# A change to a kernel

A Trainium2 kernel in raw Bass. Each change is traced through the code before it is run; then its result is given, and at the end why.

## The inputs

From the reference program:

~~~python
D_MODEL = 1024
BATCH = 1
SEQ = 256
DEPTH = 2
N_MIXERS = 2
N_HEADS = 16
HEAD_DIM = D_MODEL // N_HEADS
BLOCK_Q = 128
POOL_WINDOWS = (2, 4, 8, 16)
N_POOL_GROUPS = len(POOL_WINDOWS)
POOL_GROUP = D_MODEL // N_POOL_GROUPS
D_FF = 2816
PLE_DIM = 256
EPS = 1e-6
N_MIXERS_2 = 3
HEAD_DIM_2 = 64
N_HEADS_2 = D_MODEL // HEAD_DIM_2
D_FF_2 = 4 * D_MODEL
ROPE_THETA = 10000.0
NORM_EPS = 1e-6
NEG_INF = -1e30
NSA_KV_GROUPS = 4
NSA_CMP_LEN = 32
NSA_CMP_STRIDE = 16
NSA_CMP_HIDDEN = 4 * HEAD_DIM_2
NSA_SEL_LEN = 64
NSA_TOP_N = 16
NSA_WINDOW = 512
NSA_SEL_QBLOCK = 32
NSA_FORCE_BONUS = 1000.0
FOX_QBLOCK = 128
SWA_KV_HEADS = 2
SWA_WINDOW = 128
BAND_QBLOCK = 128
N_LAYERS_A = len(range(0, DEPTH, N_MIXERS_2))
N_LAYERS_B = len(range(1, DEPTH, N_MIXERS_2))
N_LAYERS_C = len(range(2, DEPTH, N_MIXERS_2))
_drawn_inputs = setup_inputs
def setup_inputs(seed=0):
    out = dict(first_inputs(seed))
    for name, value in second_inputs(seed + 1).items():
        if name != "x":
            out[name + "_2"] = value
    return out
def setup_inputs(seed=0):
    import zlib
    import numpy as np
    out = dict(_drawn_inputs(seed))
    spreads = {}
    factors = {'q_norm': 4.208, 'k_norm': 4.619, 'norm_ple': 5.321}
    for name, (base, spread) in spreads.items():
        noise = np.random.default_rng([zlib.crc32(name.encode()), seed]).standard_normal(out[name].shape)
        drawn = base * np.exp(spread * noise) if base else spread * noise
        out[name] = jnp.asarray(drawn.astype(out[name].dtype))
    for name, factor in factors.items():
        out[name] = (out[name] * factor).astype(out[name].dtype)
    return out
~~~

## The kernel

This version passes the check below. Parts that the changes do not touch are left out, as marked.

~~~python
from contextlib import ExitStack
import numpy as np
import concourse.bass as bass
from concourse import mybir
P = 128
TOKENS, DM = 256, 1024
TT = TOKENS // P
KC = DM // P
HEADS, DH = 16, 64
PAIRS = HEADS // 2
SLOT_HEAD = (0, 2, 1, 3)
PAIRED_HALVES = [(0, False), (2, True), (3, True), (1, False), (2, False), (0, True), (3, False), (1, True)]
GROUPS = 4
HG = HEADS // GROUPS
PLE = 256
D_FF, D_MLP = 2816, 4096
# ... lines 17 to 25 stand in the diff
NCMP = (TOKENS - CMP_LEN) // CMP_STRIDE + 1
NWIN = GROUPS * NCMP
WINP = 64
CPAD = 32
# ... lines 30 to 35 left out
MLP_TURN, MLP_TURNS = 6, 2
FFN_U = 3 * FFN_BLOCKS
MLP_U = 2 * MLP_BLOCKS
STAGES = [
# ... lines 40 to 61 left out
ACT_AT = 10240
NSA_EXP, NSA_TURNED = 0, 1536
NSA_WIN = 3072
NSA_K, NSA_V = NSA_WIN, NSA_WIN + 960
NSA_DUP = 9216
# ... lines 67 to 83 left out
        self.sem = ctx.enter_context(nc.semaphore(name))
        self.free = free
        self.seen = {}
    def due(self, who, step=1, turn=None):
        v = self.seen.get(who, 0 if who == "pe" else self.free) + step
        self.seen[who] = v
        if turn is not None:
            v = v + turn.i * turn.each[self]
        return self.sem, v
class Turn:
    def __init__(self, i, each, units):
        self.i, self.each, self.units = i, each, units
def network_kernel(nc, stream, x_in, consts_in, cols_in, p_in, count_in, table_in, out):
    f32, f32r = mybir.dt.float32, mybir.dt.float32r
    ALU, ACT, AX = mybir.AluOpType, mybir.ActivationFunctionType, mybir.AxisListType
    stages = STAGES
    starts, units_total = [], 0
    norm_of, norms_total = [], 0
    for kind, n in stages:
        starts.append(units_total)
        units_total += n
        norm_of.append(norms_total)
        norms_total += 1
    ctx = ExitStack()
    with ctx:
        def sb(name, cols, dt=f32):
            return ctx.enter_context(nc.sbuf_tensor(name, [P, cols], dt))
        cols = sb("cols", NCOLS)
        stat = sb("stat", 160)
        sb("before_hid", 16)
        hid = sb("hid", 2 * HID + P + MOVE, f32r)
# ... lines 115 to 121 stand in the diff
        sil = sb("sil", TT * 512)
        spare = sb("spare", 512)
        def hid_of(s):
            hi, lo = HID_MOVE.get(s, (0, 0))
# ... lines 126 to 134 stand in the diff
        def bank(b, a=0, n=512):
            return ps[:, b * 512 + a:b * 512 + a + n]
        def at(off, n):
            return arena[:, off:off + n]
        def f(ap):
            return ap.bitcast(f32)
        NST = [(at(0, 1024), at(3584, 512)), (at(ACT_AT, 1024), at(KT + 512, 512))]
        LOGS = sil[:, 0:1024], spare[:, 0:512]
# ... lines 143 to 151 left out
        HIDK, HIDV = at(NSA_WIN + 768, 256), at(ACT_AT, 1024)
# ... lines 153 to 179 left out
        def chunk(t, c, n=1):
            return t[:, c * TOKENS:(c + n) * TOKENS]
        def pool_u(hid, h, half, tok, a, n):
            return hid[:, tok * 512 + a:tok * 512 + a + n] if half == 0 else h[:, DM + tok * 512 + a:DM + tok * 512 + a + n]
        def pooled_chunk(hid, h, g, c, n=1):
            return chunk(h, 2 * g + c, n) if g < 2 else chunk(hid, 2 * (g - 2) + c, n)
        def heads_chunk(hid, h, k, n=1):
# ... lines 187 to 195 left out
        def lhs(t, c, tok):
            return t[:, c * TOKENS + tok * P:c * TOKENS + (tok + 1) * P]
        def unit_cols(t, u, a, n):
            s = (u % RING) * UNIT
            return t[:, s + a:s + a + n]
        ident = K("ident")
        var, rstd = stat[:, 0:TT], stat[:, 4:4 + TT]
# ... lines 203 to 208 left out
        def S(name, free=0):
            return Signal(nc, ctx, name, free)
# ... lines 211 to 214 left out
        hi_done, lo_done, unit_used = S("hi_done"), S("lo_done"), S("unit_used")
        x_ready, normed, squares_ready = S("x_ready"), S("normed"), S("squares_ready")
        copied_act, copied_dve, turned = S("copied_act"), S("copied_dve"), S("turned")
        post_rstd, rows_copied = S("post_rstd"), S("rows_copied")
        squares_added, sums_full = S("squares_added"), S("sums_full")
# ... lines 220 to 226 stand in the diff
        p_hi_done, p_ready, sg_ready = S("p_hi_done"), S("p_ready"), S("sg_ready")
        u_hi_done, pool_full, pooled = S("u_hi_done"), S("pool_full"), S("pooled")
        sq_ready, ssq_ready, rstdq_ready, qn_ready = S("sq_ready"), S("ssq_ready"), S("rstdq_ready"), S("qn_ready")
# ... lines 230 to 255 left out
        def _(sp):
# ... lines 257 to 277 left out
            for b in range(4):
                sp.wait_ge(x_ready.sem, KC * (len(stages) - 1) + 2 * b + 2)
# ... lines 280 to 282 left out
        def _(pe):
            me = "pe"
            def unit_ready(u, t=None):
                pe.wait_ge(lo_done.sem, u + 1 + (t.i * t.units if t else 0))
            def three(dst, a_hi, a_lo, b_hi, b_lo, start, stop, begun=None):
                mm = nc.tensor.matmul(dst, a_hi, b_hi, start=start, stop=False, skip_group_check=True)
                if begun:
                    mm.then_inc(begun.sem, 1)
                nc.tensor.matmul(dst, a_hi, b_lo, start=False, stop=False, skip_group_check=True)
                return nc.tensor.matmul(dst, a_lo, b_hi, start=False, stop=stop, skip_group_check=True)
            def columns(us, fresh=False, mid={}, own=None, before={}):
                per = KC // len(us)
                b0 = 2 * (blocks_done[me] % 3)
# ... lines 296 to 301 left out
                for k in range(KC):
# ... lines 303 to 307 left out
                    if fresh:
                        pe.wait_ge(*hT_ready.due(me))
# ... lines 310 to 319 left out
            def tile3(dst, u, a, b_hi, b_lo, start, stop):
                return three(dst, unit_cols(w_hi, u, a, P), unit_cols(w_lo, u, a, P), b_hi, b_lo, start, stop)
            def half(b0, m):
                return bank(b0 + m // 2, (m % 2) * TOKENS, TOKENS)
            def up(us, b0, tiles, full, fresh, t=None, mid={}, h=(hT_hi, hT_lo)):
                per = KC // len(us)
                for k in range(KC):
                    if k in mid:
                        mid[k]()
                    u = us[k // per]
                    if k % per == 0:
                        unit_ready(u, t)
                    if fresh:
                        pe.wait_ge(*hT_ready.due(me))
                    for m in range(tiles):
                        mm = tile3(half(b0, m), u, ((k % per) * tiles + m) * P, chunk(h[0], k), chunk(h[1], k),
                                   k == 0 and m % 2 == 0, k == KC - 1)
                        if full and (k, m) == (KC - 1, 1):
                            mm.then_inc(full.sem, 1)
                    if k % per == per - 1:
                        mm.then_inc(unit_used.sem, 1)
            def project(u):
                pe.wait_ge(*hT_ready.due(me, GROUPS))
# ... lines 343 to 367 left out
            def turn_rows():
                for tok, copied in enumerate((copied_act, copied_dve)):
                    pe.wait_ge(*rows_copied.due(me))
                    pe.wait_ge(*copied.due(me))
                    for c in range(KC):
                        mm = nc.tensor.matmul(turned_bank(c)[:, tok * P:(tok + 1) * P], at(tok * DM + c * P, P), ROOTS[tok],
                                              start=True, stop=True, skip_group_check=True)
# ... lines 375 to 381 stand in the diff
                    mm = nc.tensor.matmul(bank(b, TOKENS + tok * P, P), rstd[:, tok:tok + 1].broadcast_to((P, P)), ident, start=True, stop=True, skip_group_check=True)
                mm.then_inc(rstd_full.sem, 1)
            def sums(s):
                if s:
                    pe.wait_ge(x_ready.sem, KC * s)
                else:
                    pe.wait_ge(const_in.sem, 16)
                squares_ready.due(me, 4)
                pe.wait_ge(*squares_added.due(me))
                for tok in range(TT):
                    mm = nc.tensor.matmul(bank(7, tok * P, P), at(SQUARES + tok * P, P), K("ones").broadcast_to((P, P)), start=tok == 0, stop=True, skip_group_check=True)
                mm.then_inc(sums_full.sem, 1)
            def down(s, u, h, first, last, t=None, mid={}):
                high, rest = hid_of(s)
                unit_ready(u, t)
                pe.wait_ge(*hid_split.due(me, turn=t))
                for b in range(4):
                    if b in mid:
                        mid[b]()
                    for c in range(HC):
                        for m in (2 * b, 2 * b + 1):
                            mm = tile3(half(4, m), u, c * DM + m * P, chunk(high, h + c), chunk(rest, h + c),
                                       first and c == 0 and m % 2 == 0, last and c == HC - 1)
                    if b == 3:
                        mm.then_inc(unit_used.sem, 1)
                    elif last:
                        mm.then_inc(acc_full.sem, 1)
# ... lines 409 to 417 left out
            def down_rows(u, h, first, t=None):
                unit_ready(u, t)
                pe.wait_ge(*hid_split.due(me, turn=t))
                down_tiles(u, h, range(4), first)
            def down_rows_last(u, h):
                for i in range(2):
                    unit_ready(u + i)
                    pe.wait_ge(*hid_split.due(me))
                    down_tiles(u + i, h[i], (0, 2), last=i == 1)
# ... lines 427 to 437 stand in the diff
                            else:
                                pe.wait_ge(*piece_lo.due(me))
                        elif k % 4 == 0:
# ... lines 441 to 475 stand in the diff
                for k in range(KC):
                    if k == 0:
                        unit_ready(u0 + 1)
                    pe.wait_ge(*hT_ready.due(me))
                    for j in range(2):
                        for m in range(2):
                            mm = tile3(half(j, m), u0 + j, (2 * k + m) * P, chunk(h[0], k), chunk(h[1], k), k == 0 and m == 0, k == KC - 1)
                        if k == KC - 1:
                            mm.then_inc(unit_used.sem, 1)
                sums(s)
                up([u0 + 2], 2, 2, None, False, mid={3: lambda: spread(7)}, h=h)
# ... lines 487 to 498 left out
            def columns_t(us, fresh=False, mid={}):
                b0 = 2 * (blocks_done[me] % 3)
                blocks_done[me] += 1
                for tok in range(TT):
                    pe.wait_ge(*proj_free[tok].due(me))
# ... lines 504 to 509 left out
            def stick(s, u0):
# ... lines 511 to 543 left out
                def first_after():
                    for tok in range(TT):
                        pe.wait_ge(proj_free[tok].sem, 7)
                    after(0)
                def weighted(g):
                    pe.wait_ge(w_ready.sem, g + 1)
                    if g >= 2:
                        pe.wait_ge(hT_ready.sem, heads_before + g - 1)
                    wA, wB = LOGW[g]
                    for pair in range(HG // 2):
                        for tile in range(TT):
                            for j in (2 * pair, 2 * pair + 1):
# ... lines 556 to 558 left out
                                if tile == 0:
                                    nc.tensor.matmul(ps[r:r + DH, o:o + 256], v, wA[:, s * 256:(s + 1) * 256], start=True, stop=False, skip_group_check=True)
                                else:
                                    mm = nc.tensor.matmul(ps[r:r + DH, o + P:o + 256], v, wB[:, s * P:(s + 1) * P], start=False, stop=True, skip_group_check=True)
                    mm.then_inc(hT_full.sem, 1)
                def output(ks, ms):
                    for k in ks:
                        pe.wait_ge(hT_ready.sem, heads_before + k // 2 + 1)
                        for m in ms:
# ... lines 568 to 574 stand in the diff
                            elif k == KC - 1 and m % 2 == 1:
                                mm.then_inc(acc_full.sem, 1)
                def second_scores():
                    pe.wait_ge(tr_act.sem, 4)
                    scores(1)
                def free_scores():
                    for tok in range(TT):
                        pe.wait_ge(proj_free[tok].sem, 6)
                    scores(0)
                columns([u0, u0 + 1], fresh=True)
                sums(s)
# ... lines 586 to 590 left out
                for tok in range(TT):
                    pe.wait_ge(proj_free[tok].sem, 4)
# ... lines 593 to 599 left out
                columns([u0 + 10, u0 + 11], mid={2: lambda: scores(2), 4: lambda: after(1), 5: lambda: scores(3)}, own=STICK_BANKS[5], before={tok: (proj_free[tok].sem, 8) for tok in range(TT)})
                after(2)
                for tok in range(TT):
                    pe.wait_ge(proj_free[tok].sem, 9)
# ... lines 604 to 613 left out
                pe.wait_ge(hT_ready.sem, heads_before + 3)
# ... lines 615 to 617 left out
            def fox(s, u0):
# ... lines 619 to 641 left out
                def logits_and_first():
                    for k in range(KC):
                        if k == 0:
                            unit_ready(u0 + 1)
                        pe.wait_ge(*hT_ready.due(me))
# ... lines 647 to 744 left out
            def nsa(s, u0):
# ... lines 746 to 912 left out
                for k in range(KC):
# ... lines 914 to 917 left out
                    pe.wait_ge(*hT_ready.due(me))
# ... lines 919 to 974 left out
            def pool(s, u0):
                columns([u0, u0 + 1], fresh=True)
                sums(s)
                rstd_ready.due(me)
# ... lines 979 to 981 left out
                for tok in range(TT):
                    proj_free[tok].due("pe_u", 6)
                for c in range(KC):
                    if c % 4 == 0:
                        for tok in range(TT):
                            pe.wait_ge(*proj_free[tok].due("pe_u"))
# ... lines 988 to 995 stand in the diff
                        mm.then_inc(pool_full.sem, 1)
                ug = u0 + 5
                unit_ready(ug)
                for g in range(4):
# ... lines 1000 to 1011 stand in the diff
                for m in range(KC):
                    for c in range(2):
                        mm = tile3(half(4, m), u0 + 4, c * DM + m * P, chunk(hid_hi, c), chunk(hid_lo, c),
# ... lines 1015 to 1017 left out
            for s, ((kind, _), u0) in enumerate(zip(stages, starts)):
                {"ffn": ffn, "mlp": mlp, "stick": stick, "ple": ple, "pool": pool, "nsa": nsa, "fox": fox}[kind](s, u0)
                if kind in POST:
                    turn_rows()
        @block.scalar
        def _(act):
            me = "act"
            def split_to(n, t=None):
                n = min(n, units_total)
                while split[me] < n:
                    u = split[me]
                    split[me] += 1
                    more = t.i * t.units if t else 0
                    act.wait_ge(raw_in[u % RAW].sem, 16 * (u // RAW + 1) + (t.i * (16 * t.units // RAW) if t else 0))
                    if u >= RING:
                        act.wait_ge(unit_used.sem, u - RING + 1 + more)
                    r = u % RAW
                    nc.scalar.activation(unit_cols(w_hi, u, 0, UNIT), raw[:, r * UNIT:(r + 1) * UNIT], ACT.Copy).then_inc(hi_done.sem, 1)
# ... lines 1036 to 1047 left out
            def prepare(s):
                if s and stages[s - 1][0] == "ple":
                    act.wait_ge(unit_used.sem, starts[s] - 1)
                for b in range(4):
                    for c in (2 * b, 2 * b + 1):
# ... lines 1053 to 1057 left out
                        nc.scalar.activation(chunk(hT_of(s)[0], c), xs(c), ACT.Copy, scale=C("gains", s * KC + c, 1)).then_inc(hT_hi_done.sem, 1)
# ... lines 1059 to 1062 left out
            def norm_rows(end, ahead, kind):
                split_to(end + ahead)
                for b in (0, 2, 1, 3):
# ... lines 1066 to 1068 left out
                        act.wait_ge(unit_used.sem, end)
                    nc.scalar.activation(at(SQUARES + b * 512, 512), out_of(kind, b), ACT.Square, accum_out=row_squares[:, b:b + 1]).then_inc(squares_ready.sem, 1)
                    if b == 2:
                        act.wait_ge(*post_rstd.due(me))
# ... lines 1073 to 1110 stand in the diff
                    act.wait_ge(unit_used.sem, used + more)
                    nc.scalar.activation(sil[:, 0:512], bank(j % 3), ACT.Relu).then_inc(silu_done.sem, 1)
                    split_to(ahead - 1, t)
                    act.wait_ge(*hid_ready.due(me, turn=t))
                    if free is not None:
                        act.wait_ge(unit_used.sem, free + more)
                    nc.scalar.activation(chunk(hid_hi, j % 2 * HC, HC), at(ACT_AT, 512), ACT.Copy).then_inc(hid_hi_done.sem, 1)
                    split_to(ahead, t)
                one(0, u0 + 1, u0 + 6)
                one(1, u0 + 2, u0 + 7)
                one(2, u0 + 3, u0 + 8, free=u0 + 4)
                u = u0 + 4
                with act.Fori(0, MLP_TURNS) as i:
                    t = Turn(i, {hid_ready: MLP_TURN}, 2 * MLP_TURN)
                    for b in range(MLP_TURN):
                        one(3 + b, u + 2 * b + 1, u + 2 * b + 6, t, u + 2 * b + 2)
                hid_ready.due(me, MLP_TURN * (MLP_TURNS - 1))
                split[me] += 2 * MLP_TURN * (MLP_TURNS - 1)
                u += 2 * MLP_TURN * MLP_TURNS
                one(MLP_BLOCKS - 1, u + 1, u + 6, free=u + 2)
            def evacuate(dst, parts=1, own=None):
                act.wait_ge(*proj_full.due(me))
                src = bank(2 * (blocks_done[me] % 3) if own is None else own[0])
                blocks_done[me] += 1
# ... lines 1135 to 1141 stand in the diff
                        act.wait_ge(*proj_free[tok].due(me))
                    nc.scalar.activation(at(ACT_AT, DM), at(off, DM), ACT.Square).then_inc(sq_ready.sem, 1)
                def queries(i):
                    for half in range(2):
                        act.wait_ge(*qk_full.due(me))
                        nc.scalar.activation(at(i * DM + QT + half * 512, 512), bank(6 - 3 * i + half), ACT.Copy, scale=q_gain8).then_inc(tr_act.sem, 1)
                def copy(n):
                    act.wait_ge(*z_full.due(me))
                    nc.scalar.activation(LOGW[n][0], ps[:, 3 * 512:5 * 512], ACT.Copy)
                    nc.scalar.activation(LOGW[n][1], bank(5), ACT.Copy).then_inc(z_used.sem, 1)
# ... lines 1152 to 1166 left out
                act.wait_ge(rstd_ready.sem, norm_of[s] + 1)
# ... lines 1168 to 1271 left out
            def nsa(s, u0):
                def copy_duplicates(kv):
                    for b in range(2):
                        act.wait_ge(*dup_full.due(me))
                        src = bank(4 + b).rearrange("p (g t) -> p g t", g=2)
                        dst = at(NSA_DUP + kv * 1024 + b * 512, 512).rearrange("p (g t) -> p g t", g=2)
# ... lines 1278 to 1308 left out
                def scale(n):
# ... lines 1310 to 1426 left out
                scale(19)
# ... lines 1428 to 1430 left out
            def pool(s, u0):
                act.wait_ge(rstd_ready.sem, norm_of[s] + 1)
                for b in range(2):
                    b0 = 2 * (blocks_done[me] % 3)
                    blocks_done[me] += 1
                    act.wait_ge(*proj_full.due(me))
# ... lines 1437 to 1448 stand in the diff
                nc.scalar.preload_act_table(ACT.Sigmoid)
                for q in range(4):
                    act.wait_ge(*scaled.due(me))
# ... lines 1452 to 1454 left out
            nc.scalar.preload_act_table(ACT.Silu)
            act.wait_ge(cols_in_done.sem, 16)
            nc.scalar.activation(q_gain8, C("q_gain"), ACT.Copy, scale=QSCALE).then_inc(proj_free[0].sem, 3)
            for s, ((kind, n), u0) in enumerate(zip(stages, starts)):
                if kind == "ple":
                    act.wait_ge(*row_in.due(me, 16))
                    act.wait_ge(unit_used.sem, u0 - 1)
                    nc.scalar.activation(chunk(hid_hi, 0, 2), at(9216, 512), ACT.Copy).then_inc(p_hi_done.sem, 1)
# ... lines 1463 to 1476 left out
        def _(dve):
            me = "dve"
            def split_to(n, t=None):
                n = min(n, units_total)
                while split[me] < n:
                    u = split[me]
                    split[me] += 1
                    dve.wait_ge(hi_done.sem, u + 1 + (t.i * t.units if t else 0))
                    r = u % RAW
                    nc.vector.tensor_tensor(unit_cols(w_lo, u, 0, UNIT), raw[:, r * UNIT:(r + 1) * UNIT], f(unit_cols(w_hi, u, 0, UNIT)),
                                            ALU.subtract).then_inc(lo_done.sem, 1)
# ... lines 1488 to 1503 left out
            def low(s, first, n=2):
                for c in range(first, first + n):
                    dve.wait_ge(*hT_hi_done.due(me))
                    nc.vector.scalar_tensor_tensor(chunk(hT_of(s)[1], c), xs(c), C("gains", s * KC + c, 1), f(chunk(hT_of(s)[0], c)), ALU.mult, ALU.subtract).then_inc(hT_ready.sem, 1)
# ... lines 1508 to 1513 left out
            def mean_square(b):
                dve.wait_ge(*sums_full.due(me))
                nc.vector.tensor_scalar(var, ps[:, b * 512:b * 512 + TT * P:P], 1.0 / DM, EPS, ALU.mult, ALU.add).then_inc(var_ready.sem, 1)
            def take_rstd(b):
                dve.wait_ge(*rstd_full.due(me))
                nc.vector.tensor_copy(R, bank(b, TOKENS, TOKENS)).then_inc(rstd_read.sem, 1)
                dve.wait_ge(*rstd_read.due(me))
# ... lines 1521 to 1523 left out
                return ap.rearrange("p (c t) -> p c t", t=TOKENS)
            def times_rstd(dst, src, scale=None):
                if scale is None:
# ... lines 1527 to 1557 stand in the diff
                        one(2 + b, u + 3 * b, t)
                for sig, n in each.items():
                    sig.due(me, n * 3)
# ... lines 1561 to 1568 stand in the diff
                    dve.wait_ge(*silu_done.due(me, turn=t))
                    times_rstd(second, sil[:, 0:512]).then_inc(second_scaled.sem, 1)
                    dve.wait_ge(*second_scaled.due(me, turn=t))
                    if j:
                        dve.wait_ge(*hid_split.due(me, turn=t))
                    nc.vector.tensor_tensor(at(ACT_AT, 512), second, second, ALU.mult).then_inc(hid_ready.sem, 1)
                    split_to(ahead - 1, t)
                    dve.wait_ge(*hid_hi_done.due(me, turn=t))
                    h = j % 2 * HC
                    nc.vector.tensor_tensor(chunk(hid_lo, h, HC), at(ACT_AT, 512), f(chunk(hid_hi, h, HC)), ALU.subtract).then_inc(hid_split.sem, 1)
                    split_to(ahead, t)
# ... lines 1580 to 1586 left out
                each = {silu_done: MLP_TURN, second_scaled: MLP_TURN, hid_hi_done: MLP_TURN, hid_split: MLP_TURN}
# ... lines 1588 to 1597 left out
            def add_to_x(s, kind, end, post):
                more = s + 1 < len(stages)
                if kind in POST:
                    split_to(end + (2 if kind == "nsa" else 3))
                    given = 4 * (s + 1 + post)
                    for tok in range(TT):
# ... lines 1604 to 1607 left out
                        nc.vector.scalar_tensor_tensor(var[:, tok:tok + 1], row_squares[:, tok + 2:tok + 3], 1.0 / DM, half_var[:, tok:tok + 1],
                                                       ALU.mult, ALU.add).then_inc(var_ready.sem, 1)
                        nc.vector.tensor_copy(rows_of_out(tok + 2), out_of(kind, tok + 2)).then_inc(rows_copied.sem, 1)
# ... lines 1611 to 1614 left out
                    nc.vector.tensor_scalar(ROOTS[1], ident, rstd[:, 1:2], None, ALU.mult).then_inc(copied_dve.sem, 1)
                    def add(c):
                        if c % 2 == 0:
                            dve.wait_ge(*turned.due(me))
                        nc.vector.scalar_tensor_tensor(xs(c), turned_bank(c), C("post_gains", post * KC + c, 1), xs(c),
                                                       ALU.mult, ALU.add).then_inc(x_ready.sem, 1)
# ... lines 1621 to 1650 left out
            def evacuate(dst, done, parts=1, own=None):
# ... lines 1652 to 1656 left out
                nc.vector.tensor_scalar(dst, src, rstd[:, 1:2], None, ALU.mult).then_inc(proj_free[1].sem, 1)
            def evacuate_t(dsts, done, scale=None):
                b0 = 2 * (blocks_done[me] % 3)
                blocks_done[me] += 1
                dve.wait_ge(*proj_full.due(me))
                times_rstd(dsts[0], bank(b0), scale).then_inc(proj_free[0].sem, 1)
                dve.wait_ge(unit_used.sem, done)
# ... lines 1664 to 1670 stand in the diff
                        dve.wait_ge(*qk_full.due(me))
                        nc.vector.tensor_scalar(at(i * DM + KT + half * 512, 512), bank(b + half), C("k_gain"), None, ALU.mult).then_inc(tr_dve.sem, 1)
                def head_sums():
                    dve.wait_ge(*sq_ready.due(me))
                    nc.vector.tensor_reduce(ssq, at(ACT_AT, DM).rearrange("p (a d) -> p a d", d=DH), AX.X, ALU.add).then_inc(ssq_ready.sem, 1)
                def normed_heads(off):
                    rows = at(off, DM).rearrange("p (a d) -> p a d", d=DH)
                    dve.wait_ge(*rstdq_ready.due(me))
                    nc.vector.tensor_tensor(rows, rows, rstdq.unsqueeze(2).broadcast_to((P, HEADS, DH)), ALU.mult).then_inc(qn_ready.sem, 1)
# ... lines 1680 to 1697 left out
                dve.wait_ge(rstd_ready.sem, norm_of[s] + 1)
# ... lines 1699 to 1741 left out
            def fox(s, u0):
                def columns_taken(i):
                    g, part = divmod(i, 3)
                    dve.wait_ge(unit_used.sem, u0 + 2 + i)
                    times_rstd(at((QT, KT)[part] + g * 512, 512), bank(4 + i % 4 if i else 1), None if part else QSCALE).then_inc(qk_taken.sem, 1)
# ... lines 1747 to 1815 left out
            def nsa(s, u0):
# ... lines 1817 to 1829 left out
                def windows(kv):
# ... lines 1831 to 1834 left out
                    dst = at(NSA_WIN + kv * 16 * NWIN, 16 * NWIN).rearrange("p (j g b) -> p j g b", j=hf, g=GROUPS)
# ... lines 1836 to 1841 left out
                def maxima(n):
# ... lines 1843 to 1845 left out
                    if br == "cmp":
                        S = exps(n)[0][:, 0:256]
# ... lines 1848 to 1913 left out
                def hidden_values():
                    dve.wait_ge(*hid_cmp.due(me))
                    dve.wait_ge(*zeros_ready.due(me, 2))
                    for fc in range(2):
                        dst = HIDV[:, fc * 512:(fc + 1) * 512].rearrange("p (g r c) -> p g r c", g=GROUPS, r=HG)
# ... lines 1919 to 2053 left out
            def pool(s, u0):
                mean_square(7)
                proj_full.due(me, 2)
                dve.wait_ge(rstd_ready.sem, norm_of[s] + 1)
                for b in range(2):
                    b0 = 2 * (blocks_done[me] % 3)
# ... lines 2060 to 2072 stand in the diff
                    if b < 3:
                        dve.wait_ge(*pool_full.due(me))
                    else:
                        dve.wait_ge(unit_used.sem, u0 + 5)
                    inv = at(7168 + b * TOKENS, TOKENS).unsqueeze(1).broadcast_to((P, 2, TOKENS))
                    nc.vector.tensor_tensor(at(2048 + b * 512, 512).rearrange("p (c t) -> p c t", c=2),
                                            bank(b).rearrange("p (c t) -> p c t", c=2), inv, ALU.mult).then_inc(pooled.sem, 1)
# ... lines 2080 to 2082 left out
            def ple(s, u0):
# ... lines 2084 to 2086 left out
                for q in range(4):
                    if q % 2 == 0:
                        dve.wait_ge(*gu_full.due(me))
                    else:
                        dve.wait_ge(unit_used.sem, u0 + 1 + q)
                    times_rstd(at(q * 512, 512), bank(q)).then_inc(scaled.sem, 1)
                    if q == 1:
                        split_to(u0 + 7)
            nc.vector.memset(nhalf, -0.5).then_inc(proj_free[1].sem, 3)
# ... lines 2096 to 2105 left out
            for s, ((kind, n), u0, nxt) in enumerate(zip(stages, starts, stages[1:] + [("", 0)])):
                split_to(u0 + (5 if kind in ("stick", "pool") else 3))
                {"ffn": ffn, "mlp": mlp, "stick": stick, "ple": ple, "pool": pool, "nsa": nsa, "fox": fox}[kind](s, u0)
                if nxt[0] == "ple":
                    dve.wait_ge(*p_hi_done.due(me))
                    row_in.due(me, 16)
                    nc.vector.tensor_tensor(chunk(hid_lo, 0, 2), at(9216, 512), f(chunk(hid_hi, 0, 2)), ALU.subtract).then_inc(p_ready.sem, 1)
# ... lines 2113 to 2115 left out
        def _(pool):
# ... lines 2117 to 2123 left out
            def inverse_rms_of_tokens():
                pool.wait_ge(*var_ready.due(me))
                nc.gpsimd.tensor_tensor(rstd, var, nhalf[:, 0:TT], ALU.pow).then_inc(rstd_ready.sem, 1)
# ... lines 2127 to 2139 left out
            def nsa():
                pool.dma_start(at(TABLE, NTABLE), table_in).then_inc(row_in.sem, 16)
                pool.wait_ge(row_in.sem, 64)
                def times_cos(n, done, dst):
                    pool.wait_ge(taken.sem, done)
                    nc.gpsimd.tensor_tensor(dst.rearrange("p (c t) -> p c t", c=2), QS[(n - 1) % 2].rearrange("p (c t) -> p c t", c=2),
                                            table("cos").unsqueeze(1).broadcast_to((P, 2, TOKENS)), ALU.mult).then_inc(cos_done.sem, 1)
# ... lines 2147 to 2228 left out
def ffn_units(gu, down):
    up = [as_units(chunks(np.concatenate([gu[:, 256 * j:256 * (j + 1)], gu[:, D_FF + 256 * j:D_FF + 256 * (j + 1)]], axis=1)))
          for j in range(FFN_BLOCKS)]
    return interleave(up, [as_units(chunks(down[256 * j:256 * (j + 1)])) for j in range(FFN_BLOCKS)])
def mlp_units(w_up, w_down):
    up = [as_units(chunks(w_up[:, 256 * j:256 * (j + 1)])) for j in range(MLP_BLOCKS)]
    down = [as_units(chunks(w_down[256 * j:256 * (j + 1)])) for j in range(MLP_BLOCKS)]
# ... lines 2236 to 2297 left out
def kernel(**inputs):
# ... lines 2299 to 2301 left out
    units = []
# ... lines 2303 to 2346 left out
~~~

## The check

Each version is built for the chip and then run in the instruction-level simulator with its race detector on. The run must end, and the outputs must be finite and agree with the reference within bounds. A version can fail by a data race, a semaphore race, a deadlock, NaN or inf, wrong values, a read of memory that it has not written, or a refusal by the build. The simulator fills memory that was never written with NaN and refuses most reads of bytes that still belong to an earlier tile. The race detector takes semaphore waits and drains, with what follows from them, as order. Queue order serves between TensorE's matmuls and transposes, except in the row-tile case below; on another engine it does not order a compute instruction's write after an earlier compute instruction's read, whatever the distance. It also counts as data races, when nothing orders them, two engines on one PSUM bank and 32-partition quadrant, reads included; two matmuls from different row tiles of one tiling mode into one bank and quadrant; and two Pool instructions in which different Q7 cores both read or both write the same 16 partitions, the cores being counted from each operand's start partition. A wait on an engine's compute instruction covers its earlier compute instructions. Most reads of SBUF or PSUM bytes last written under another tensor's name are refused, padding included.

## Change 1, to the kernel above

~~~diff
--- before.py
+++ after.py
@@ -17,9 +17,9 @@
 FFN_BLOCKS = D_FF // 256
 MLP_BLOCKS = D_MLP // 256
 HID = 4 * 256
-MOVE = 16
-HID_MOVE = {s: (8, 8) for s in (0, 2, 4, 6)}
-H_MOVE = {s: (8, 8) for s in (8, 9, 10, 11)}
+MOVE, HGAP = 16, 64
+HID_MOVE = {s: (8, 8) for s in (0, 2, 4, 6, "mixed")}
+H_MOVE = {s: (8, 8) for s in (0, 2, 3, 4, 6, 7, 8, 9, 10, 11, "mixed")}
 HC = 2
 WINDOWS = (2, 4, 8, 16)
 CMP_LEN, CMP_STRIDE = 32, 16
@@ -115,7 +115,7 @@
         const = sb("const", NCONST)
         sb("before_w", 24)
         w_hi, w_lo = sb("w_hi", RING * UNIT, f32r), sb("w_lo", RING * UNIT, f32r)
-        hT = sb("hT", 2 * KC * TOKENS + MOVE, f32r)
+        hT = sb("hT", 2 * KC * TOKENS + HGAP + MOVE, f32r)
         raw = sb("raw", RAW * UNIT)
         X = sb("X", KC * TOKENS)
         arena = sb("arena", NARENA)
@@ -126,9 +126,10 @@
             return hid[:, hi:HID + hi], hid[:, HID + P + lo:2 * HID + P + lo]
         def hT_of(s):
             hi, lo = H_MOVE.get(s, (0, 0))
-            return hT[:, hi:KC * TOKENS + hi], hT[:, KC * TOKENS + lo:2 * KC * TOKENS + lo]
+            return hT[:, hi:KC * TOKENS + hi], hT[:, KC * TOKENS + HGAP + lo:2 * KC * TOKENS + HGAP + lo]
         hid_hi, hid_lo = hid_of(None)
         hT_hi, hT_lo = hT_of(None)
+        mixed_hid, mixed_h = hid_of("mixed"), hT_of("mixed")
         R = spare[:, 0:TOKENS]
         ROOTS = [spare[:, tok * P:(tok + 1) * P] for tok in range(TT)]
         ps = ctx.enter_context(nc.psum_tensor("ps", [P, 8 * 512], f32))
@@ -220,7 +221,7 @@
         var_ready, rstd_ready, rstd_full, rstd_read = S("var_ready"), S("rstd_ready"), S("rstd_full"), S("rstd_read")
         hT_full, hT_hi_done, hT_ready = S("hT_full"), S("hT_hi_done"), S("hT_ready")
         gu_full, scaled, silu_done, second_scaled = S("gu_full"), S("scaled"), S("silu_done"), S("second_scaled")
-        rows_ready, rows_turned = S("rows_ready"), S("rows_turned")
+        gate_scaled, up_scaled = S("gate_scaled"), S("up_scaled")
         hid_ready, hid_hi_done, hid_split = S("hid_ready"), S("hid_hi_done"), S("hid_split")
         acc_full = S("acc_full")
         proj_full, proj_free = S("proj_full"), [S("proj_free0", 3), S("proj_free1", 3)]
@@ -375,7 +376,7 @@
                         if tok == 1 and c % 2 == 1:
                             mm.then_inc(turned.sem, 1)
             def rstd_reads(s):
-                return norm_of[s] + 1 - sum(kind in ("stick", "pool", "ffn") for kind, _ in stages[:s])
+                return norm_of[s] + 1 - sum(kind in ("stick", "pool") for kind, _ in stages[:s])
             def spread(b):
                 pe.wait_ge(*rstd_ready.due(me))
                 for tok in range(TT):
@@ -427,11 +428,12 @@
                 down_tiles(u, h[0], (1, 3))
                 down_tiles(u + 1, h[1], (1, 3), last=True)
             def ffn(s, u0):
-                def up_rows(us, b0, fresh, t, mid):
+                h = hT_of(s)
+                def first_products(us, b0, fresh, t, mid):
                     for k in range(KC):
                         if k in mid:
                             mid[k]()
-                        u, a = us[k // 4], k % 4 * 512
+                        u = us[k // 4]
                         if s == 0 and u < 3:
                             if k % 4 == 3:
                                 unit_ready(u)
@@ -441,35 +443,26 @@
                             unit_ready(u, t)
                         if fresh:
                             pe.wait_ge(*hT_ready.due(me))
-                        for tok in range(TT):
-                            mm = three(bank(b0 + tok), lhs(hT_hi, k, tok), lhs(hT_lo, k, tok), unit_cols(w_hi, u, a, 512), unit_cols(w_lo, u, a, 512),
-                                       k == 0, k == KC - 1)
-                            if (k, tok) == (KC - 1, 0):
+                        for m in range(4):
+                            mm = tile3(half(b0, m), u, (k % 4 * 4 + m) * P, chunk(h[0], k), chunk(h[1], k), k == 0 and m % 2 == 0, k == KC - 1)
+                            if (k, m) == (KC - 1, 1):
                                 mm.then_inc(gu_full.sem, 1)
                         if k % 4 == 3:
                             mm.then_inc(unit_used.sem, 1)
-                def turn(j, t=None):
-                    pe.wait_ge(*rows_ready.due(me, turn=t))
-                    for c in range(HC):
-                        for tok in range(TT):
-                            mm = nc.tensor.transpose(bank(2 * (j % 2), c * TOKENS + tok * P, P), at(ACT_AT + tok * 256 + c * P, P), ident)
-                    mm.then_inc(rows_turned.sem, 1)
-                def one(j, u, t=None, mid={}, in_down={}):
-                    up_rows([u, u + 1], 2 * (j % 2), j == 0, t, mid)
+                def one(j, u, t=None, mid={}):
+                    first_products([u, u + 1], 2 * (j % 2), j == 0, t, mid)
                     if j:
-                        down(s, u + 2, 0, j == 1, False, t, in_down)
+                        down(s, u + 2, 0, j == 1, False, t)
                 one(0, u0, mid={6: lambda: sums(s)} if s else {})
-                rstd_ready.due(me)
-                one(1, u0 + 2, mid={4: lambda: turn(0)} if s else {1: lambda: sums(s), 6: lambda: turn(0)})
+                one(1, u0 + 2, mid={2: lambda: spread(7)} if s else {1: lambda: sums(s), 3: lambda: spread(7)})
                 u = u0 + 5
                 with pe.Fori(0, 4) as i:
-                    t = Turn(i, {hid_split: 2, rows_ready: 2}, 6)
+                    t = Turn(i, {hid_split: 2}, 6)
                     for b in range(2):
-                        one(2 + b, u + 3 * b, t, {1: lambda: turn(1 + b, t)})
+                        one(2 + b, u + 3 * b, t)
                 hid_split.due(me, 2 * 3)
-                rows_ready.due(me, 2 * 3)
                 u += 24
-                one(FFN_BLOCKS - 1, u, mid={1: lambda: turn(FFN_BLOCKS - 2)}, in_down={2: lambda: turn(FFN_BLOCKS - 1)})
+                one(FFN_BLOCKS - 1, u)
                 down(s, u + 3, HC, False, True)
             def mlp(s, u0):
                 h = hT_of(s)
@@ -568,7 +561,7 @@
                             v = u0 + 12 + 2 * (k // 4) + m // 4
                             if k % 4 == 0:
                                 unit_ready(v)
-                            mm = tile3(half(4, m), v, ((k % 4) * 4 + m % 4) * P, chunk(hT_hi, k), chunk(hT_lo, k),
+                            mm = tile3(half(4, m), v, ((k % 4) * 4 + m % 4) * P, chunk(mixed_h[0], k), chunk(mixed_h[1], k),
                                        k == 0 and m % 2 == 0, k == KC - 1)
                             if (k, m) in ((3, 3), (3, 5), (KC - 1, 4), (KC - 1, KC - 1)):
                                 mm.then_inc(unit_used.sem, 1)
@@ -988,8 +981,8 @@
                     for tt in range(TT):
                         rhs = unit_cols(w_hi, ub, (tt * 4 + c // 2) * TOKENS, TOKENS)
                         dst = bank(c // 2, (c % 2) * TOKENS, TOKENS)
-                        nc.tensor.matmul(dst, pool_u(hid_hi, hT_hi, c // 4, tt, c % 4 * P, P), rhs, start=tt == 0, stop=False, skip_group_check=True)
-                        mm = nc.tensor.matmul(dst, pool_u(hid_lo, hT_lo, c // 4, tt, c % 4 * P, P), rhs, start=False, stop=tt == 1, skip_group_check=True)
+                        nc.tensor.matmul(dst, pool_u(mixed_hid[0], mixed_h[0], c // 4, tt, c % 4 * P, P), rhs, start=tt == 0, stop=False, skip_group_check=True)
+                        mm = nc.tensor.matmul(dst, pool_u(mixed_hid[1], mixed_h[1], c // 4, tt, c % 4 * P, P), rhs, start=False, stop=tt == 1, skip_group_check=True)
                     if c == KC - 1:
                         mm.then_inc(unit_used.sem, 1)
                     elif c % 2 == 1:
@@ -1000,12 +993,12 @@
                     pe.wait_ge(*hT_ready.due(me))
                     for m in (2 * g, 2 * g + 1):
                         for c in range(2):
-                            mm = tile3(half(4, m), ug, (g * 2 + c) * 256 + (m % 2) * P, pooled_chunk(hid_hi, hT_hi, g, c), pooled_chunk(hid_lo, hT_lo, g, c),
+                            mm = tile3(half(4, m), ug, (g * 2 + c) * 256 + (m % 2) * P, pooled_chunk(mixed_hid[0], mixed_h[0], g, c), pooled_chunk(mixed_hid[1], mixed_h[1], g, c),
                                        c == 0 and m % 2 == 0, c == 1)
                     mm.then_inc((acc_full if g < 3 else unit_used).sem, 1)
             def ple(s, u0):
-                up([u0, u0 + 1], 0, 4, gu_full, True, mid={6: lambda: sums(s)})
-                up([u0 + 2, u0 + 3], 2, 4, gu_full, False, mid={1: lambda: spread(7)})
+                up([u0, u0 + 1], 0, 4, gu_full, True, mid={6: lambda: sums(s)}, h=hT_of(s))
+                up([u0 + 2, u0 + 3], 2, 4, gu_full, False, mid={1: lambda: spread(7)}, h=hT_of(s))
                 unit_ready(u0 + 4)
                 pe.wait_ge(*p_ready.due(me))
                 pe.wait_ge(rstd_read.sem, rstd_reads(s))
@@ -1073,38 +1066,37 @@
                         nc.scalar.activation(ROOTS[0], ident, ACT.Copy, scale=rstd[:, 0:1]).then_inc(copied_act.sem, 1)
                 post_rstd.due(me)
             def ffn(s, u0):
-                act.wait_ge(rstd_ready.sem, norm_of[s] + 1)
                 def one(j, u, t=None):
                     more = t.i * t.units if t else 0
-                    b0 = 2 * (j % 2)
                     last = j == FFN_BLOCKS - 1
                     ahead = u + 2 + RING
                     if last:
                         split_to(ahead - 2)
-                    act.wait_ge(*gu_full.due(me, turn=t))
-                    nc.scalar.activation(sil[:, 0:256], bank(b0, 0, 256), ACT.Silu, scale=rstd[:, 0:1]).then_inc(silu_done.sem, 1)
-                    act.wait_ge(unit_used.sem, u + 2 + more)
-                    nc.scalar.activation(sil[:, 256:512], bank(b0 + 1, 0, 256), ACT.Silu, scale=rstd[:, 1:2]).then_inc(silu_done.sem, 1)
+                    act.wait_ge(*gate_scaled.due(me, turn=t))
+                    nc.scalar.activation(sil[:, 0:512], at(ACT_AT, 512), ACT.Silu).then_inc(silu_done.sem, 1)
                     if j:
                         split_to(ahead - 1, t)
                     else:
                         split_to(u0 + 6)
-                    act.wait_ge(*rows_turned.due(me, turn=t))
-                    nc.scalar.activation(chunk(hid_of(s)[0], HC if last else 0, HC), bank(b0), ACT.Copy).then_inc(hid_hi_done.sem, 1)
+                    act.wait_ge(*hid_ready.due(me, turn=t))
+                    if j and not last:
+                        act.wait_ge(unit_used.sem, u + 3 + more)
+                    nc.scalar.activation(chunk(hid_of(s)[0], HC if last else 0, HC), at(ACT_AT, 512), ACT.Copy).then_inc(hid_hi_done.sem, 1)
                     if not last:
                         split_to(ahead, t)
                 one(0, u0)
                 one(1, u0 + 2)
                 u = u0 + 5
                 with act.Fori(0, 4) as i:
-                    t = Turn(i, {gu_full: 2, rows_turned: 2}, 6)
+                    t = Turn(i, {gate_scaled: 2, hid_ready: 2}, 6)
                     for b in range(2):
                         one(2 + b, u + 3 * b, t)
-                gu_full.due(me, 2 * 3)
-                rows_turned.due(me, 2 * 3)
+                gate_scaled.due(me, 2 * 3)
+                hid_ready.due(me, 2 * 3)
                 split[me] += 3 * 6
                 u += 24
                 one(FFN_BLOCKS - 1, u)
+                gu_full.due(me, FFN_BLOCKS)
             def mlp(s, u0):
                 def one(j, used, ahead, t=None, free=None):
                     more = t.i * t.units if t else 0
@@ -1135,7 +1127,7 @@
                 nc.scalar.activation(dst, src if parts == 1 else src.rearrange("p (s d) -> p s d", s=parts), ACT.Copy, scale=rstd[:, 0:1]).then_inc(proj_free[0].sem, 1)
             def transposed_high(n, b=None):
                 act.wait_ge(*hT_full.due(me))
-                nc.scalar.activation(chunk(hT_hi, 2 * n, 2), bank(6 + n % 2 if b is None else b), ACT.Copy).then_inc(hT_hi_done.sem, 1)
+                nc.scalar.activation(chunk(mixed_h[0], 2 * n, 2), bank(6 + n % 2 if b is None else b), ACT.Copy).then_inc(hT_hi_done.sem, 1)
             def stick(s, u0):
                 def squares(off):
                     for tok in range(TT):
@@ -1437,12 +1429,12 @@
                     for tok in range(TT):
                         if b or tok:
                             act.wait_ge(unit_used.sem, u0 + 2 * b + 2)
-                        nc.scalar.activation(pool_u(hid_hi, hT_hi, b, tok, 0, 512), bank(b0 + tok), ACT.Copy, scale=rstd[:, tok:tok + 1]).then_inc(u_hi_done.sem, 1)
+                        nc.scalar.activation(pool_u(mixed_hid[0], mixed_h[0], b, tok, 0, 512), bank(b0 + tok), ACT.Copy, scale=rstd[:, tok:tok + 1]).then_inc(u_hi_done.sem, 1)
                     if b == 0:
                         split_to(u0 + 8)
                 for g in range(4):
                     act.wait_ge(*pooled.due(me))
-                    nc.scalar.activation(pooled_chunk(hid_hi, hT_hi, g, 0, 2), at(2048 + g * 512, 512), ACT.Copy).then_inc(hT_hi_done.sem, 1)
+                    nc.scalar.activation(pooled_chunk(mixed_hid[0], mixed_h[0], g, 0, 2), at(2048 + g * 512, 512), ACT.Copy).then_inc(hT_hi_done.sem, 1)
                 split_to(u0 + 9)
             def ple(s, u0):
                 gu_full.due(me, 2)
@@ -1527,31 +1519,37 @@
                     return nc.vector.tensor_tensor(chunked(dst), chunked(src), by_token(2), ALU.mult)
                 return nc.vector.scalar_tensor_tensor(chunked(dst), chunked(src), scale, by_token(2), ALU.mult, ALU.mult)
             def ffn(s, u0):
+                gate, ups = at(ACT_AT, 512), at(ACT_AT + 512, 512)
                 def one(j, u, t=None):
+                    more = t.i * t.units if t else 0
                     b0 = 2 * (j % 2)
                     last = j == FFN_BLOCKS - 1
                     ahead = u + 2 + RING
                     if last:
                         split_to(ahead - 2)
-                    for tok in range(TT):
-                        dve.wait_ge(*silu_done.due(me, turn=t))
-                        ins = nc.vector.scalar_tensor_tensor(at(ACT_AT + tok * 256, 256), bank(b0 + tok, 256, 256), rstd[:, tok:tok + 1],
-                                                             sil[:, tok * 256:(tok + 1) * 256], ALU.mult, ALU.mult)
-                    ins.then_inc(rows_ready.sem, 1)
+                    dve.wait_ge(*gu_full.due(me, turn=t))
+                    if j:
+                        dve.wait_ge(*hid_split.due(me, turn=t))
+                    times_rstd(gate, bank(b0)).then_inc(gate_scaled.sem, 1)
+                    dve.wait_ge(unit_used.sem, u + 2 + more)
+                    times_rstd(ups, bank(b0 + 1)).then_inc(up_scaled.sem, 1)
+                    dve.wait_ge(*up_scaled.due(me, turn=t))
+                    dve.wait_ge(*silu_done.due(me, turn=t))
+                    nc.vector.tensor_tensor(gate, ups, sil[:, 0:512], ALU.mult).then_inc(hid_ready.sem, 1)
                     if j:
                         split_to(ahead - 1, t)
                     dve.wait_ge(*hid_hi_done.due(me, turn=t))
                     h = HC if last else 0
-                    nc.vector.tensor_tensor(chunk(hid_of(s)[1], h, HC), bank(b0), f(chunk(hid_of(s)[0], h, HC)), ALU.subtract).then_inc(hid_split.sem, 1)
+                    nc.vector.tensor_tensor(chunk(hid_of(s)[1], h, HC), gate, f(chunk(hid_of(s)[0], h, HC)), ALU.subtract).then_inc(hid_split.sem, 1)
                     if not last:
                         split_to(ahead, t)
                 mean_square(7)
                 split_to(u0 + 5)
-                dve.wait_ge(rstd_ready.sem, norm_of[s] + 1)
+                take_rstd(7)
                 one(0, u0)
                 one(1, u0 + 2)
                 u = u0 + 5
-                each = {silu_done: 4, hid_hi_done: 2}
+                each = {gu_full: 2, up_scaled: 2, silu_done: 2, hid_hi_done: 2, hid_split: 2}
                 with dve.Fori(0, 4) as i:
                     t = Turn(i, each, 6)
                     for b in range(2):
@@ -1561,8 +1559,7 @@
                 split[me] += 3 * 6
                 u += 24
                 one(FFN_BLOCKS - 1, u)
-                gu_full.due(me, FFN_BLOCKS)
-                hid_split.due(me, FFN_BLOCKS)
+                hid_split.due(me)
             def mlp(s, u0):
                 second = at(ACT_AT + 512, 512)
                 def one(j, ahead, t=None):
@@ -1664,7 +1661,7 @@
                 times_rstd(dsts[1], bank(b0 + 1), scale).then_inc(proj_free[1].sem, 1)
             def transposed_low(g, b=None):
                 dve.wait_ge(*hT_hi_done.due(me))
-                nc.vector.tensor_tensor(chunk(hT_lo, 2 * g, 2), bank(6 + g % 2 if b is None else b), f(chunk(hT_hi, 2 * g, 2)), ALU.subtract).then_inc(hT_ready.sem, 1)
+                nc.vector.tensor_tensor(chunk(mixed_h[1], 2 * g, 2), bank(6 + g % 2 if b is None else b), f(chunk(mixed_h[0], 2 * g, 2)), ALU.subtract).then_inc(hT_ready.sem, 1)
             def stick(s, u0):
                 def keys(i, b):
                     for half in range(2):
@@ -2060,13 +2057,13 @@
                     blocks_done[me] += 1
                     for tok in range(TT):
                         dve.wait_ge(*u_hi_done.due(me))
-                        nc.vector.scalar_tensor_tensor(pool_u(hid_lo, hT_lo, b, tok, 0, 512), bank(b0 + tok), rstd[:, tok:tok + 1],
-                                                       f(pool_u(hid_hi, hT_hi, b, tok, 0, 512)), ALU.mult, ALU.subtract).then_inc(proj_free[tok].sem, 1)
+                        nc.vector.scalar_tensor_tensor(pool_u(mixed_hid[1], mixed_h[1], b, tok, 0, 512), bank(b0 + tok), rstd[:, tok:tok + 1],
+                                                       f(pool_u(mixed_hid[0], mixed_h[0], b, tok, 0, 512)), ALU.mult, ALU.subtract).then_inc(proj_free[tok].sem, 1)
                     if b == 0:
                         split_to(u0 + 8)
                 def pooled_low(g):
                     dve.wait_ge(*hT_hi_done.due(me))
-                    nc.vector.tensor_tensor(pooled_chunk(hid_lo, hT_lo, g, 0, 2), at(2048 + g * 512, 512), f(pooled_chunk(hid_hi, hT_hi, g, 0, 2)),
+                    nc.vector.tensor_tensor(pooled_chunk(mixed_hid[1], mixed_h[1], g, 0, 2), at(2048 + g * 512, 512), f(pooled_chunk(mixed_hid[0], mixed_h[0], g, 0, 2)),
                                             ALU.subtract).then_inc(hT_ready.sem, 1)
                 dve.wait_ge(*row_in.due(me, 16))
                 for b in range(4):
~~~

### Trace

1. Hunks in order.
 - Constants: `HGAP = 64`; `HID_MOVE` and `H_MOVE` gain "mixed"; `H_MOVE` also gains 0, 2, 3, 4, 6, 7.
 - `hT` grows by 64 columns and its low half starts at 2048+64.
 - `mixed_hid` and `mixed_h` are new views.
 - Signals `rows_ready`/`rows_turned` become `gate_scaled`/`up_scaled`.
 - `rstd_reads` now counts ffn.
 - PE ffn: features go on partitions, the transposes go, and `spread(7)` enters.
 - stick output, pool and ple take the moved views.
 - ACT ffn: one Silu from `at(ACT_AT, 512)`, then a copy to hid.
 - DVE ffn: `take_rstd(7)`, then `gate` and `ups` in the arena.
 - The transposed and pool writers on ACT and DVE take the mixed views.

2. Bounds of hT: moved high is columns 8..2056 and moved low is 2120..4168; unmoved low is 2112..4160. The tensor holds 4096+64+16 = 4176. High ends at 2056, below 2112. For hid, high is 8..1032 and low 1160..2184, against 2048+128+16 = 2192. The growth is 256 bytes a partition, and the total cannot be formed from the printed lines.

3. Do writer and reader of a moved hT agree? `prepare` and `low` write through `hT_of(s)`; ffn and ple now read through `hT_of(s)`. The `columns` operands and STAGES are left out. Unmoved keys 1 and 5 fit stick and pool, which use `columns`.

4. Pool: could the 8-column move make the halves overlap? `pool_u` half 1 is h columns 1024..2048, physical 1032..2056. `pooled_chunk` for g=0,1 is physical 8..1032. These are disjoint. Half 1 is written after `act.wait_ge(unit_used.sem, u0 + 2 * b + 2)` with b=1, so after all four column units stopped reading the unmoved hT. The pooled and u readers all changed with the writers. The next ffn has the same move of 8, so chunk boundaries coincide while `prepare` follows the accumulators.

5. Stick: `transposed_high`, `transposed_low` and the output read all use `mixed_h`. Chunk pair n spills 8 columns past its unmoved place; would a projection still read there? The last projection is u0+10 and u0+11, and the printed wait for `proj_free[tok].sem, 9` is 3+6, all six blocks. The exact calls of `weighted` are left out.

6. PE layout in ffn. A unit holds four k-chunks of 512 columns: gate 256, up 256. Offset `(k % 4 * 4 + m) * P` gives gate tiles for m=0,1 in bank b0 and up tiles for m=2,3 in b0+1. `start` is set for k=0 and even m; odd m finds cleared bits and overwrites, as the Trainium skill's PSUM page describes for groups at disjoint columns. The `gu_full` increment at (7,1) completes bank b0. Bank b0+1 is read after `unit_used` reaches u+2, which is both product units.

7. Bank reuse. Block j+2 returns to block j's banks. Between them PE runs `down` in block j+1, which waits for `hid_split` of j, after DVE's reads of both banks. For j=0: `one(1)` waits for value 1 and `one(2)` then writes banks 0 and 1. Closed by `pe.wait_ge(*hid_split.due(me, turn=t))`.

8. Bank 7 holds the sums, then the spread, then output tiles 6 and 7. The spread follows `rstd_ready`, which follows DVE's read of the sums. The first down has no `rstd_read` wait; could it overwrite the spread under DVE's copy? It waits for the first `hid_split`, issued after DVE itself waited for `rstd_read`. Ordered.

9. Semaphore totals for 11 blocks, i in 0..3.
 - DVE `gu_full`: 1+1+2+6+1 = 11; ACT skips with `gu_full.due(me, FFN_BLOCKS)`.
 - `gate_scaled`, `silu_done`, `hid_ready`, `hid_hi_done`: 11 each, with 2 a turn.
 - DVE `hid_split`: ten waits (blocks 1..10) plus the closing `hid_split.due(me)`, 11. PE: ten, plus the last `down`, 11.
 - PE `rstd_ready`: one, now inside `spread`. `rstd_reads` subtracts only stick and pool, matching the new `take_rstd`.

10. Arena and sil hazards. DVE writes `gate` for j after waiting for `hid_split` of j-1; that subtract had waited for `hid_hi_done`, so ACT's copy has read the old gate. The same wait covers the old `ups` and `sil` reads. The product overwrites `gate` after `silu_done`, so ACT's Silu read is over; `ups` is read after `up_scaled`. ACT copies after `hid_ready`, which also covers DVE's read of `sil` before the next Silu.

11. Hid reuse. ACT's copy for j overwrites slot 0 read by down j-1. It waits `u + 3 + more`: j=1, u=u0+2 gives u0+5, which includes down unit u0+4. For j=2, u=u0+5 gives u0+8, including down1 at u0+7. In a middle trip, i=1 adds 6. The last block uses slot HC. DVE's low write follows `hid_hi_done`.

12. R: `take_rstd` writes `spare` and waits for `rstd_read` before use; `times_rstd` has one PSUM and one SBUF input, legal on VectorE. The values are silu(gate·rstd)·(up·rstd) with rstd per token along the free axis. ACT no longer reads rstd, so losing its `rstd_ready` wait leaves nothing open; Pool's next rstd write follows PE's read through `rstd_full`, DVE and `var_ready`.

13. Could the start deadlock? ACT blocks on the first `gate_scaled`, which needs DVE through `split_to(u0 + 5)` and `take_rstd`, and so PE's spread at k=2 of block 1. PE needs unit u0+2, which DVE splits by the stage's start (`split_to(u0 + 3)`). DVE's `split_to(u0 + 5)` needs ACT's high copies of u0+3 and u0+4 before ACT reaches `gate_scaled`. Before the change ACT's first Silu did not depend on that point of DVE. How far ACT splits before the stage is in the left-out loop after the ple branch and in `prepare`. This stays open; no printed line shows a cycle.

14. Steady splits: ACT's `split_to(ahead - 1)` in block j needs `unit_used` u+1, already given by products j. ACT's wait for u+3 needs down j-1, which needs only `hid_split` of j-1. No cycle there.

15. Weighing: the riskiest new access is DVE rewriting `gate` while ACT may still read it, closed by DVE's `hid_split` wait after `hid_hi_done`. Bank 7 is closed by PE's first `hid_split` wait. The remaining doubts are the hidden split depth on ACT and hidden readers of the unmoved hT. The printed lines lead to a forecast of a pass, with a deadlock at the first ffn block as the likeliest alternative.

Verdict before the run: it passes the check (chance of passing: 77 in 100).

### Result

The version passed the check. It also gave the right result on a Trainium2 chip.

## Why change 1 passed

A near version failed with a data race:

~~~text
RaceCondition: Single-core race (core 0)
WRITE(hid) without proper synchronization with prior op READ(hid) which is PE instruction #238, but this WRITE is only synchronized with PE instructions through #196.
Prior Instruction I-375 :  PE Matmult out=[dt.float32@ps_set+3840:[[4096, 128], [1, 256]]] in=[dt.float32r@hid_set+8:[[2192, 128], [1, 256]], dt.float32r@w_lo_set+9088:[[12288, 128], [1, 128]]] start_tensor_calc=False stop_tensor_calc=False tile_size=(128, 128) tile_position=(0, 0) 
[cut]
~~~

From that version to this one:

~~~diff
--- before.py
+++ after.py
@@ -1080,4 +1080,6 @@
                         split_to(u0 + 6)
                     act.wait_ge(*hid_ready.due(me, turn=t))
+                    if j and not last:
+                        act.wait_ge(unit_used.sem, u + 3 + more)
                     nc.scalar.activation(chunk(hid_of(s)[0], HC if last else 0, HC), at(ACT_AT, 512), ACT.Copy).then_inc(hid_hi_done.sem, 1)
                     if not last:
~~~

The change was most exposed at ACT's copy into slot 0 of `hid`. In the old code it waited for `rows_turned`. For blocks 1 to 9 PE issued `turn(j)` inside the next block's products, after the `down` reading the previous hidden values, and a wait on an engine's compute instruction covers its earlier compute instructions. The new copy waits for `hid_ready`, which DVE signals without any wait for that `down`. `act.wait_ge(unit_used.sem, u + 3 + more)` restores the order.

The near version lacked only that wait. Its message fits block 1 of stage 0. Two blocks of 96 products, two matmuls of sums and two of spread end at #196. `down` then issues 48 matmuls. The 42nd, #238, is b=3, c=0, m=7 with `w_lo`: output column 3840 is half 7 from bank 4, and `w_lo` offset 9088 is 4·2048 + 896, unit u0+4. It reads `hid` from column 8. The unsynchronized WRITE is likely the copy for j=1. The value u0+5 counts unit u0+4, whose increment sits on the last matmul of that `down`.

The deciding rule, that a write needs a semaphore path from another engine's earlier read, comes from the message and the stated check.

The trace in hindsight. The forecast was right. Step 11 decided it: its values u0+5 for j=1 and u0+8 for j=2 recount correctly, and it names the wait whose removal gave the near version's race. Step 15 ranked the gate rewrite as riskiest instead; that one is closed too, by DVE's `hid_split` wait.

Step 13 is false in part: "PE's spread at k=2 of block 1" holds for later stages, while stage 0 has `3: lambda: spread(7)`, so k=3. Its conclusion is unaffected. Step 14 says that `down` "needs only `hid_split` of j-1", but `down` also calls `unit_ready(u, t)`; the printed earlier splits cover that unit, so this adds no cycle.

Steps 3, 5 and 13 rested on left-out lines: the `columns` operands, the `weighted` calls and ACT's split depth before the stage. The pass settles these doors for this program in the check. The totals of 11 in step 9 recount correctly.

To carry over. When a change removes a PE round trip between producer and copy, list which earlier PE reads its semaphore also covered. Check that the new wait still covers the last matmul reading the buffer being overwritten.
